# A change to a kernel

A Trainium2 kernel in raw Bass. Each change is traced through the code before it is run; then its result is given, and at the end why.

## The inputs

From the reference program:

~~~python
D_MODEL = 1024
BATCH = 1
SEQ = 1024
DEPTH = 1
MEM_LEN = 256
ROPE_THETA = 10000.0
MAX_POS_OFFSET = 1024
RET_HEADS = 4
RET_DK = 64
RET_DV = 64
RET_CHUNK = 128
RET_W = RET_HEADS * RET_DV
SGU_GROUPS = 4
SGU_DIM = 64
SGU_CHUNK = 128
SGU_W = SGU_GROUPS * SGU_DIM
MLA_HEADS = 8
MLA_Q_RANK = 256
MLA_KV_RANK = 128
MLA_NOPE = 64
MLA_ROPE = 32
MLA_V = 64
MLA_W = MLA_HEADS * MLA_V
ATTN_BLOCK = 128
D_MIX = RET_W + SGU_W + MLA_W
IN_COLS = 4 * RET_W + 2 * SGU_W + MLA_Q_RANK + MLA_KV_RANK + MLA_ROPE
XA_HEADS = 4
XA_DIM = 128
XA_W = XA_HEADS * XA_DIM
N_EXPERTS = 16
N_GROUPS = 4
EXPERTS_PER_GROUP = N_EXPERTS // N_GROUPS
TOP_K = 2
D_EXPERT = 256
DEEPNORM_ALPHA = (2 * DEPTH) ** 0.25
DEEPNORM_BETA = (8 * DEPTH) ** -0.25
LN_EPS = 1e-5
kernel_name = 'hybrid_retention_sgu_mla_moe'
~~~

The reference program's inputs, by name, type and shape:

~~~text
x: float32 [1, 1024, 1024]
mem: float32 [1, 256, 1024]
positions: int32 [1, 1024]
w_in: float32 [1, 1024, 1952]
w_out: float32 [1, 1024, 1024]
sgu_ln_g: float32 [1, 256]
sgu_ln_b: float32 [1, 256]
sgu_w: float32 [1, 4, 128, 128]
sgu_b: float32 [1, 4, 128]
mla_q_norm_g: float32 [1, 256]
mla_w_uq: float32 [1, 256, 768]
mla_kv_norm_g: float32 [1, 128]
mla_w_ukv: float32 [1, 128, 1024]
xa_wq: float32 [1, 1024, 512]
xa_wk: float32 [1, 1024, 512]
xa_wv: float32 [1, 1024, 512]
xa_wo: float32 [1, 512, 1024]
ln_mix_g: float32 [1, 1024]
ln_mix_b: float32 [1, 1024]
ln_xa_g: float32 [1, 1024]
ln_xa_b: float32 [1, 1024]
ln_moe_g: float32 [1, 1024]
ln_moe_b: float32 [1, 1024]
router_w: float32 [1024, 16]
router_bias: float32 [16]
expert_w_gate: float32 [1, 16, 1024, 256]
expert_w_up: float32 [1, 16, 1024, 256]
expert_w_down: float32 [1, 16, 256, 1024]
~~~

## The kernel

This version passes the check below. Parts that the changes do not touch are left out, as marked.

~~~python
import math
import concourse.bass as bass
import numpy as np
from concourse import mybir
f32 = mybir.dt.float32
f32r = mybir.dt.float32r
i32 = mybir.dt.int32
bf16 = mybir.dt.bfloat16
ACT = mybir.ActivationFunctionType
ALU = mybir.AluOpType
AX = mybir.AxisListType
P = 128
S, D = 1024, 1024
NT = S // P
KD = D // P
MEM = 256
RH, RD = 4, 64
RW = RH * RD
SG, SD = 4, 64
SW = SG * SD
MH, NOPE, ROPE, MV = 8, 64, 32, 64
MQ = NOPE + ROPE
QR, KVR = 256, 128
MW = MH * MV
XH, XD = 4, 128
# ... lines 26 to 35 left out
MLA_SCALE = MQ ** -0.5
XA_SCALE = XD ** -0.5
NEG = -1.0e30
CH_QK, CH_VG, CH_UV, CH_LAT = range(4)
CHUNK_W = [2 * RW, 2 * RW, 2 * SW, QR + KVR + ROPE]
CHUNK_AT = [0, 2 * RW, 4 * RW, 4 * RW + 2 * SW]
IN_COLS = sum(CHUNK_W)
C_ID, C_MASK, C_DEC, C_QDEC, C_INNER, C_ST, C_FREQ, C_TRI = 0, 128, 256, 768, 1024, 1280, 1282, 1346
# ... lines 44 to 46 left out
def constants():
    c = np.zeros((P, C_COLS), np.float64)
    r = np.arange(P)
    lg = np.log1p(-(2.0 ** (-5.0 - np.arange(RH))))
    c[:, C_ID:C_ID + P] = np.eye(P)
    c[:, C_MASK:C_MASK + P] = np.where(r[None, :] <= r[:, None], 0.0, NEG)
    for h in range(RH):
        diff = r[None, :] - r[:, None]
        dec = np.where(diff >= 0, np.exp(lg[h] * np.maximum(diff, 0)), 0.0) * RD ** -0.5
        c[:, C_DEC + P * h:C_DEC + P * (h + 1)] = dec
        c[:, C_INNER + RD * h:C_INNER + RD * (h + 1)] = (np.exp(lg[h] * (P - 1 - r)) * RD ** -0.5)[:, None]
        rows = slice(RD * (h % 2), RD * (h % 2) + RD)
        c[rows, C_QDEC + P * (h // 2):C_QDEC + P * (h // 2) + P] = np.exp(lg[h] * (r + 1))[None, :]
        c[rows, C_ST + h // 2] = np.exp(lg[h] * P)
    fr, fm = ((10000.0 ** (-np.arange(0, d, 2, dtype=np.float32) / np.float32(d)).astype(np.float64))
              .astype(np.float32) for d in (RD, ROPE))
# ... lines 63 to 73 left out
def project(nc, k):
# ... lines 75 to 110 left out
    rstd_ready = k.sem("rstd_ready")
# ... lines 112 to 114 left out
    with nc.psum_tensor("unit_ps", [P, 4, 512], f32) as ps, \
            nc.Block() as block:
        units = [(c, t) for c in (CH_QK, CH_LAT, CH_UV, CH_VG) for t in range(NT)]
# ... lines 118 to 132 left out
        def _(sp):
            for c in range(4):
                for s in range(KD):
# ... lines 136 to 145 left out
                    if n == 2:
                        sp.dma_start(k.cst[:], A["cst"]).then_inc(small_loaded, 16)
# ... lines 148 to 159 left out
        def _(act):
# ... lines 161 to 176 left out
            for u, (c, t) in enumerate(units):
# ... lines 178 to 180 left out
                if c == CH_VG:
                    act.activation(k.rv[:, t, :], ps[:, b, 0:RW], ACT.Copy).then_inc(act_part, 1)
                    if t >= 2:
                        act.wait_ge(unit_taken, u - 1)
                    act.activation(xraw[:, t % 2, 0:RW], ps[:, b, RW:2 * RW], ACT.Tanh, scale=0.5).then_inc(act_part, 1)
# ... lines 186 to 194 left out
        def _(pe):
            def part(u, s):
                c, t = units[u]
# ... lines 198 to 214 left out
            for u in range(BANKS, len(units)):
# ... lines 216 to 219 left out
        def _(dve):
            chain = [0]
            def link(ins):
                chain[0] += 1
                ins.then_inc(dve_chain, 1)
                dve.wait_ge(dve_chain, chain[0])
            def split_w(c, s):
# ... lines 227 to 229 left out
                dve.tensor_tensor(wlo[:, s, 0:w], wraw[:, s, 0:w], whi[:, s, 0:w].bitcast(f32), ALU.subtract)\
                   .then_inc(w_lo_done, 1)
            def reduce_angles(s):
# ... lines 233 to 236 left out
                if s == 2:
                    dve.wait_ge(small_loaded, 32)
                    link(dve.tensor_copy(posf[:], posi[:]))
                    freq = k.cst[:, None, C_FREQ:C_FREQ + NF]
                    link(dve.tensor_tensor(ang[:], over(posf[:, :, None], [P, NT, NF]), over(freq, [P, NT, NF]), ALU.mult))
                elif s == 3:
                    link(dve.tensor_scalar(turns[:], ang[:], 1.0 / (2 * math.pi), magic, ALU.mult, ALU.add))
                    link(dve.tensor_scalar(turns[:], turns[:], magic, None, ALU.subtract))
                elif s in (4, 5):
                    for part in ((p1, p2) if s == 4 else (p3,)):
                        link(dve.scalar_tensor_tensor(ang[:], turns[:], -part, ang[:], ALU.mult, ALU.add))
                elif s == 6:
# ... lines 249 to 251 left out
                    dve.tensor_scalar(turns[:], turns[:], math.pi / 2, None, ALU.add).then_inc(angles, 1)
            def prepare_weights():
# ... lines 254 to 258 left out
                dve.tensor_tensor(k.wsg[:], k.wsg[:], over(k.cst[:, None, C_TRI:C_TRI + P], [P, SG, P]), ALU.mult)\
                   .then_inc(k.up_ready, 1)
            for s in range(KD):
                dve.wait_ge(x_hi_done, s + 1)
                dve.tensor_tensor(xlo[:, s, :], xraw[:, s % RAWX, :], xhi[:, s, :].bitcast(f32), ALU.subtract)\
# ... lines 264 to 268 left out
            for u, (c, t) in enumerate(units):
# ... lines 270 to 274 left out
                if c == CH_QK:
# ... lines 276 to 281 left out
                    a4, b4, o4 = (z.rearrange("p (g i f) -> p g i f", i=2, f=32) for z in (ta[:], tb[:], k.qk[:, t, :]))
                    dve.tensor_tensor(o4[:, :, 0, :], a4[:, :, 0, :], b4[:, :, 1, :], ALU.subtract)
                    link(dve.tensor_tensor(o4[:, :, 1, :], b4[:, :, 0, :], a4[:, :, 1, :], ALU.add))
                elif c == CH_LAT:
# ... lines 286 to 289 left out
                    dve.tensor_tensor(k.kr[:, t, 0:16], ta[:, 0:16], tb[:, 16:32], ALU.subtract)
                    link(dve.tensor_tensor(k.kr[:, t, 16:32], tb[:, 0:16], ta[:, 16:32], ALU.add))
                    dve.wait_ge(rstd_ready, t + 1)
# ... lines 293 to 295 left out
                elif c == CH_UV:
# ... lines 297 to 299 left out
                    dve.wait_ge(rstd_ready, NT + t + 1)
                    dve.tensor_scalar(ta[:, 0:SW], ps[:, b, SW:2 * SW], mv[:, 0:1], rs[:, 0:1], ALU.subtract, ALU.mult)\
# ... lines 302 to 304 left out
                    link(dve.tensor_tensor(k.sv[:, t, :], tb[:, 0:SW], bsg[:], ALU.add))
                else:
                    dve.wait_ge(act_part, 3 * NT + 2 * t + 2)
                    dve.scalar_tensor_tensor(k.sg[:, t, :], xraw[:, t % 2, 0:RW], 1.0, ps[:, b, RW:2 * RW], ALU.add, ALU.mult)\
                       .then_inc(unit_taken, 1)
        @block.gpsimd
        def _(pool):
            chain = [0]
            def link(ins):
                chain[0] += 1
                ins.then_inc(pool_chain, 1)
                pool.wait_ge(pool_chain, chain[0])
            link(pool.memset(halfs[:], -0.5))
            for t in range(NT):
                pool.wait_ge(act_part, 2 * t + 2)
                link(pool.tensor_scalar(ssq[:, t, 0:1], ssq[:, t, 0:1], 1.0 / QR, EPS, ALU.mult, ALU.add))
                link(pool.tensor_scalar(ssq[:, t, 1:2], ssq[:, t, 1:2], 1.0 / KVR, EPS, ALU.mult, ALU.add))
                if t:
                    pool.wait_ge(unit_taken, NT + t)
                pool.tensor_tensor(rs[:], ssq[:, t, :], halfs[:], ALU.pow).then_inc(rstd_ready, 1)
            for t in range(NT):
                pool.wait_ge(var_ready, t + 1)
                link(pool.tensor_scalar(mv[:, 1:2], mv[:, 1:2], EPS, None, ALU.add))
                pool.wait_ge(unit_taken, 2 * NT + t)
                pool.tensor_tensor(rs[:, 0:1], mv[:, 1:2], halfs[:, 0:1], ALU.pow).then_inc(rstd_ready, 1)
def prepare(nc, k):
    at, A, cst = k.at, k.dram, k.cst
    lat = at("lat_T", 185, [P, 2, QR + KVR])
    qkt = at("qk_T", 188, [P, 2, 4 * P])
    wuq, wukv, wsg, sgb = k.wuq, k.wukv, k.wsg, k.sgb
    sc = at("ret_scores", 204, [P, RH, P])
    qdt = at("ret_qd", 206, [P, 2 * P])
    mv4 = at("ret_mv", 10.25, [P, RH, 2])
    st4 = at("ret_stat", 10.375, [P, RH, 6])
    rs4 = at("ret_rstd", 10.5, [P, RH])
    half4 = at("ret_half", 10.5625, [P, RH])
    ve4 = at("ret_var", 10.625, [P, RH])
    state = at("ret_state", 10.75, [P, 2, 2 * RD])
    qtok = at("q_tok", 89, [P, 2, MH, MQ])
    ta = at("mla_rope_a", 95, [P, MH, ROPE])
    tb = at("mla_rope_b", 96, [P, MH, ROPE])
    kd = at("ret_kd", 97, [P, 2, RH, RD])
    on = at("ret_on", 99, [P, RH, RD])
    ident = cst[:, C_ID:C_ID + P]
    HD = 4 * MQ
    state_zeroed = k.sem("state_zeroed")
    lat_t = k.sem("lat_t")
    qk_t = k.sem("qk_t")
    v_sum = k.sem("v_sum")
    q_sum = k.sem("q_sum")
    sc_sum = k.sem("sc_sum")
    kv_sum = k.sem("kv_sum")
    out_sum = k.sem("out_sum")
    kn_sum = k.sem("kn_sum")
    q_t = k.sem("q_t")
    lat_copied = k.sem("lat_copied")
    qk_copied = k.sem("qk_copied")
    v_copied = k.sem("v_copied")
    qn_copied = k.sem("qn_copied")
    kn_copied = k.sem("kn_copied")
    qT_copied = k.sem("qT_copied")
    kr_copied = k.sem("kr_copied")
    qd_made = k.sem("qd_made")
# ... lines 368 to 374 stand in the diff
    dve_chain = k.sem("chain2")
# ... lines 376 to 381 stand in the diff
                if t:
                    pe.wait_ge(kr_copied, t)
                pe.transpose(ps[:, 0, 0:P], k.cq[:, t, 0:P], ident)
                pe.transpose(ps[:, 0, P:2 * P], k.cq[:, t, P:2 * P], ident)
                pe.transpose(ps[:, 0, 2 * P:3 * P], k.ckv[:, t, :], ident)
                pe.transpose(ps[0:ROPE, 0, 3 * P:4 * P], k.kr[:, t, :], ident).then_inc(lat_t, 1)
            def ret_T(t):
                if t:
                    pe.wait_ge(qk_copied, t)
                for j in range(4):
                    last = pe.transpose(ps[:, 1, j * P:(j + 1) * P], k.qk[:, t, j * P:(j + 1) * P], ident)
                last.then_inc(qk_t, 1)
            latents_T(0)
            ret_T(0)
            for t in range(NT):
                b = t % 2
                if t == 0:
                    pe.wait_ge(state_zeroed, 1)
                    pe.wait_ge(k.up_ready, 3)
# ... lines 401 to 404 left out
                if t:
                    pe.wait_ge(qT_copied, 2 * t)
# ... lines 407 to 412 left out
                if t:
                    pe.wait_ge(kn_copied, 2 * t)
                    pe.wait_ge(state_made, t)
                for h in (0, 2, 1, 3):
                    r = slice(RD * (h % 2), RD * (h % 2) + RD)
                    q, kk = (qkt[r, b, (j + h // 2) * P:(j + h // 2 + 1) * P] for j in (0, 2))
                    o = ps[:, 5 + h % 2, (h % 2) * 2 * P + (h // 2) * P:(h % 2) * 2 * P + (h // 2 + 1) * P]
                    last = pe.matmul(o, kk, q, start=True, stop=True)
                last.then_inc(sc_sum, 1)
                if t:
                    pe.wait_ge(out_taken, t)
                for g in range(SG):
                    pe.matmul(ps[:, 7, RW + g * SD:RW + (g + 1) * SD], wsg[:, g, :],
                              k.sv[:, t, g * SD:(g + 1) * SD], start=True, stop=True)
                pe.wait_ge(sc_decayed, t + 1)
                pe.wait_ge(qd_made, t + 1)
                for j in range(2):
                    pe.matmul(ps[:, 7, j * P:(j + 1) * P], qdt[:, j * P:(j + 1) * P], state[:, j, :], start=True, stop=False)
                    for h in (2 * j, 2 * j + 1):
# ... lines 432 to 444 stand in the diff
                    last = pe.matmul(ps[:, 5, j * P:(j + 1) * P], wukv[:, j * P:(j + 1) * P],
                                     lat[:, b, QR:QR + KVR], start=True, stop=True)
                last.then_inc(kn_sum, 1)
                pe.wait_ge(q_rotated, t + 1)
                for h in range(MH):
                    last = pe.transpose(ps[0:MQ, 3 + h // 4, (h % 4) * P:(h % 4 + 1) * P], qtok[:, b, h, :], ident)
                last.then_inc(q_t, 1)
        @block.scalar
        def _(act):
            def copy_latents(t):
                act.wait_ge(lat_t, t + 1)
                act.activation(lat[:, t % 2, :], ps[:, 0, 0:QR + KVR], ACT.Copy).then_inc(lat_copied, 1)
                act.wait_ge(qk_t, t + 1)
                if t >= 2:
                    act.wait_ge(qd_made, t - 1)
                act.activation(qkt[:, t % 2, :], ps[:, 1, :], ACT.Copy).then_inc(qk_copied, 1)
            copy_latents(0)
            for t in range(NT):
                tok = slice(t * P, (t + 1) * P)
                act.wait_ge(v_sum, t + 1)
                act.activation(k.v[:, t, :], ps[:, 2, :], ACT.Copy).then_inc(v_copied, 1)
                act.wait_ge(q_sum, t + 1)
                act.activation(qtok[:, t % 2, :, 0:NOPE].rearrange("p (j h) d -> p j h d", j=2),
                               ps[:, 3:5, 0:HD].rearrange("p j (h d) -> p j h d", d=MQ)[:, :, :, 0:NOPE], ACT.Copy)\
                   .then_inc(qn_copied, 1)
                if t + 1 < NT:
                    copy_latents(t + 1)
                act.wait_ge(kn_sum, t + 1)
                for j in range(2):
                    act.activation(k.kT[0:NOPE, j:MH:2, tok],
# ... lines 475 to 481 stand in the diff
        @block.vector
        def _(dve):
            chain = [0]
            def link(ins):
                chain[0] += 1
                ins.then_inc(dve_chain, 1)
                dve.wait_ge(dve_chain, chain[0])
            dve.memset(state[:], 0.0).then_inc(state_zeroed, 1)
            for t in range(NT):
                b = t % 2
                tok = slice(t * P, (t + 1) * P)
                dve.wait_ge(lat_copied, t + 1)
                dve.tensor_copy(k.kT[NOPE:MQ, :, tok], over(ps[0:ROPE, 0:1, 3 * P:4 * P], [ROPE, MH, P]))\
                   .then_inc(kr_copied, 1)
                dve.wait_ge(qk_copied, t + 1)
                if t:
                    dve.wait_ge(out_sum, t)
                dve.tensor_tensor(qdt[:], qkt[:, b, 0:2 * P], cst[:, C_QDEC:C_QDEC + 2 * P], ALU.mult).then_inc(qd_made, 1)
                dve.wait_ge(sc_sum, t + 1)
                decay = cst[:, C_DEC:C_DEC + RH * P].rearrange("p (h n) -> p h n", n=P)
                for j in range(2):
                    last = dve.tensor_tensor(sc[:, j:RH:2, :], ps[:, 5 + j, 2 * P * j:2 * P * (j + 1)].rearrange("p (h n) -> p h n", n=P),
                                             decay[:, j:RH:2, :], ALU.mult)
                last.then_inc(sc_decayed, 1)
                dve.wait_ge(qn_copied, t + 1)
                x = ps[:, 3:5, 0:HD].rearrange("p j (h d) -> p j h d", d=MQ)[:, :, :, NOPE:MQ]
                for j in range(2):
                    cb, sb_ = (over(z[:, t:t + 1, 32:64], [P, 4, ROPE]) for z in (k.cos, k.sin))
                    dve.tensor_tensor(ta[:, 4 * j:4 * j + 4, :], x[:, j], cb, ALU.mult)
                    last = dve.tensor_tensor(tb[:, 4 * j:4 * j + 4, :], x[:, j], sb_, ALU.mult)
                link(last)
                if t >= 2:
                    dve.wait_ge(q_t, t - 1)
                dve.tensor_tensor(qtok[:, b, :, NOPE:NOPE + 16], ta[:, :, 0:16], tb[:, :, 16:32], ALU.subtract)
                dve.tensor_tensor(qtok[:, b, :, NOPE + 16:MQ], tb[:, :, 0:16], ta[:, :, 16:32], ALU.add).then_inc(q_rotated, 1)
                dve.wait_ge(out_sum, t + 1)
                for h in range(RH):
                    last = dve.bn_stats(st4[:, h, :], ps[:, 7, h * RD:(h + 1) * RD])
                link(last)
                for h in range(RH):
                    last = dve.bn_aggr(mv4[:, h, :], st4[:, h, :])
                last.then_inc(var_ready, 1)
# ... lines 524 to 544 stand in the diff
            def link(ins):
                chain[0] += 1
                ins.then_inc(pool_chain, 1)
                pool.wait_ge(pool_chain, chain[0])
            link(pool.memset(half4[:], -0.5))
# ... lines 550 to 557 stand in the diff
                    pool.wait_ge(out_taken, t)
                pool.tensor_tensor(rs4[:], ve4[:], half4[:], ALU.pow).then_inc(rstd_ready, 1)
def attend(nc, k):
    at, A, cst = k.at, k.dram, k.cst
    prob = at("prob", 12, [P, 2, 2, 4 * P])
    probT = at("prob_T", 20, [P, 2, 2, 4 * P])
    nmx = at("neg_max", 28, [P, 2, 2])
    rsum = at("row_sum", 28.0625, [P, NT, MH])
    rinv = at("row_inv", 28.5, [P, NT, MH])
# ... lines 567 to 572 stand in the diff
    p_t = k.sem("p_t")
    pT_copied = k.sem("pT_copied")
    pT_copied_act = k.sem("pT_copied_act")
# ... lines 576 to 587 stand in the diff
            for t in range(SLOTS // P):
                sp.dma_start(k.xs_dram[t * P:(t + 1) * P, :], zeros[:]).then_inc(k.rows_zeroed, 16)
                sp.dma_start(k.z_dram[t * P:(t + 1) * P, :], zeros[:, 0:D]).then_inc(k.rows_zeroed, 16)
        def parts(u):
            i, h = units[u]
            return [(h, 0, i + 1), (h + 1, 0, i + 1)] if i < 4 else [(h, 0, 4), (h, 4, i + 1)]
        @block.tensor
        def _(pe):
            def scores(u):
                i = units[u][0]
                if u >= 2:
                    pe.wait_ge(exps, 2 * (u - 1))
                for j, (h, a, z) in enumerate(parts(u)):
                    last = pe.matmul(sps[:, u % 2, j, 0:(z - a) * P], k.qT[0:MQ, h, i * P:(i + 1) * P], k.kT[0:MQ, h, a * P:z * P],
                                     start=True, stop=True)
                last.then_inc(scored, 1)
            def turn(u):
                pe.wait_ge(exps, 2 * (u + 1))
                for j, (h, a, z) in enumerate(parts(u)):
                    if u:
                        pe.wait_ge(pT_copied if j == 0 else pT_copied_act, u)
                    for m in range(z - a):
                        last = pe.transpose(tps[:, j, m * P:(m + 1) * P], prob[:, u % 2, j, m * P:(m + 1) * P], ident)
                    last.then_inc(p_t, 1)
            def values(u):
                i, h0 = units[u]
                pe.wait_ge(pT_copied, u + 1)
# ... lines 615 to 620 stand in the diff
                                         k.v[:, m, h * MV:(h + 1) * MV], start=(m == 0), stop=(m == i))
                last.then_inc(pv_done, 1)
            n = len(units)
            for u in range(n + 2):
                if u < n:
                    scores(u)
                if 0 <= u - 2:
                    values(u - 2)
                if 0 <= u - 1 < n:
                    turn(u - 1)
        @block.scalar
        def _(act):
            for u in range(len(units) + 1):
                if u < len(units):
                    i, h = units[u]
                    act.wait_ge(max_ready, u + 1)
                    if u >= 2:
                        act.wait_ge(p_t, 2 * (u - 1))
                    if i < 4:
                        for j in range(2):
# ... lines 641 to 644 left out
                                       sps[:, u % 2].rearrange("p j n -> p (j n)")[:, 0:(i + 1) * P], ACT.Exp,
                                       bias=nmx[:, u % 2, 0:1], accum_out=rsum[:, i, h:h + 1]).then_inc(exps, 2)
                if u >= 1:
                    v = u - 1
                    _, a, z = parts(v)[1]
                    act.wait_ge(p_t, 2 * (v + 1))
                    if v >= 2:
                        act.wait_ge(pv_done, v - 1)
                    act.activation(probT[:, v % 2, 1, 0:(z - a) * P], tps[:, 1, 0:(z - a) * P], ACT.Copy).then_inc(pT_copied_act, 1)
        @block.vector
        def _(dve):
            chain = [0]
            def link(ins):
                chain[0] += 1
                ins.then_inc(dve_chain, 1)
                dve.wait_ge(dve_chain, chain[0])
            def take(i):
                dve.wait_ge(pv_done, units.index((i + 1, 0)) if i + 1 < NT else len(units))
                link(dve.reciprocal(rinv[:, i, :], rsum[:, i, :]))
# ... lines 664 to 670 stand in the diff
                    s = sps[:, u % 2].rearrange("p j n -> p (j n)")
                    d = sps[:, u % 2, :, i * P:(i + 1) * P] if i < 4 else s[:, None, i * P:(i + 1) * P]
                    link(dve.tensor_tensor(d, d, over(cst[:, None, C_MASK:C_MASK + P], [P, d.shape[1], P]), ALU.add))
                    if u >= 2:
                        dve.wait_ge(exps, 2 * (u - 1))
                    if i < 4:
                        dve.tensor_reduce(nmx[:, u % 2, :], sps[:, u % 2, :, 0:(i + 1) * P], AX.X, ALU.max, negate=True).then_inc(max_ready, 1)
                    else:
                        dve.tensor_reduce(nmx[:, u % 2, 0:1], s[:, 0:(i + 1) * P], AX.X, ALU.max, negate=True).then_inc(max_ready, 1)
                if u >= 1:
                    v = u - 1
                    _, a, z = parts(v)[0]
                    dve.wait_ge(p_t, 2 * v + 1)
                    if v >= 2:
                        dve.wait_ge(pv_done, v - 1)
                    dve.tensor_copy(probT[:, v % 2, 0, 0:(z - a) * P], tps[:, 0, 0:(z - a) * P]).then_inc(pT_copied, 1)
                    if units[v][0] and v == units.index((units[v][0], 0)) + 1:
                        take(units[v][0] - 1)
            take(NT - 1)
# ... lines 690 to 692 left out
def mix_out(nc, k):
    at, A, cst = k.at, k.dram, k.cst
# ... lines 695 to 701 left out
    st = at("ln1_st", 201.625, [P, 2, 6])
# ... lines 703 to 705 left out
    ident = cst[:, C_ID:C_ID + P]
# ... lines 707 to 716 left out
    var_ready, rstd_ready = k.sem("ln1_var"), k.sem("ln1_rstd")
    dve_chain, pool_chain = k.sem("chain4"), k.sem("pool_chain4")
    with nc.psum_tensor("mixT_ps", [P, 2, 2, 512], f32) as tps, \
            nc.psum_tensor("mix_acc", [P, 2, 2, 512], f32) as acc, \
# ... lines 721 to 736 left out
        def _(pe):
            def turn(t):
                if t >= 2:
                    pe.wait_ge(m_lo, t - 1)
                for j in range(KD):
                    src = k.mixA if j < 4 else k.mixB
# ... lines 743 to 746 left out
            for t in range(NT):
# ... lines 748 to 752 left out
                for s in range(KD):
# ... lines 754 to 756 left out
                    for j in range(2):
                        o, c = acc[:, t % 2, j, :], slice(512 * j, 512 * j + 512)
# ... lines 759 to 786 left out
        def _(dve):
            chain = [0]
            def link(ins):
                chain[0] += 1
                ins.then_inc(dve_chain, 1)
                dve.wait_ge(dve_chain, chain[0])
            def rest(t):
                dve.wait_ge(m_hi, t + 1)
                dve.tensor_tensor(mlo[:, t % 2].rearrange("p s c -> p (s c)"), tps[:, t % 2].rearrange("p j c -> p (j c)"),
                                  mhi[:, t % 2].rearrange("p s c -> p (s c)").bitcast(f32), ALU.subtract).then_inc(m_lo, 1)
            def norm(t):
                dve.wait_ge(rstd_ready, t + 1)
                link(dve.scalar_tensor_tensor(tmp[:], x1[:, t, 0:D], mv[:, t % 2, 0:1], g[:], ALU.subtract, ALU.mult))
                link(dve.scalar_tensor_tensor(x1[:, t, 0:D], tmp[:], rs[:, t % 2:t % 2 + 1], b[:], ALU.mult, ALU.add))
            rest(0)
            for s in range(KD):
                dve.wait_ge(w_hi, s + 1)
                dve.tensor_tensor(wlo[:, s, :], wraw[:, s, :], whi[:, s, :].bitcast(f32), ALU.subtract).then_inc(w_lo, 1)
            dve.wait_ge(loaded, 160)
            for t in range(NT):
# ... lines 807 to 809 left out
                dve.scalar_tensor_tensor(x1[:, t, 0:D], x1[:, t, 0:D], ALPHA, acc[:, t % 2].rearrange("p j c -> p (j c)"), ALU.mult, ALU.add)\
                   .then_inc(taken, 1)
                dve.wait_ge(taken, t + 1)
                for j in range(2):
                    last = dve.bn_stats(st[:, j, :], x1[:, t, 512 * j:512 * j + 512])
                link(last)
                dve.bn_aggr(mv[:, t % 2, :], st[:].rearrange("p j c -> p (j c)")).then_inc(var_ready, 1)
# ... lines 817 to 819 left out
            for s in range(KD):
                dve.wait_ge(q_hi, s + 1)
                dve.tensor_tensor(k.wq_lo[:, s, :], rawq[:, s, :], k.wq_hi[:, s, :].bitcast(f32), ALU.subtract)
# ... lines 823 to 826 left out
        def _(pool):
            chain = [0]
            def link(ins):
                chain[0] += 1
                ins.then_inc(pool_chain, 1)
                pool.wait_ge(pool_chain, chain[0])
            link(pool.memset(half[:], -0.5))
            for t in range(NT):
                pool.wait_ge(var_ready, t + 1)
                link(pool.tensor_scalar(mv[:, t % 2, 1:2], mv[:, t % 2, 1:2], EPS, None, ALU.add))
                pool.tensor_tensor(rs[:, t % 2:t % 2 + 1], mv[:, t % 2, 1:2], half[:], ALU.pow).then_inc(rstd_ready, 1)
def cross_attend(nc, k):
    at, A, cst = k.at, k.dram, k.cst
# ... lines 840 to 844 left out
    qT = at("xqT", 87, [P, XH, P])
# ... lines 846 to 856 left out
    st = at("ln2_st", 201.625, [P, 2, 6])
# ... lines 858 to 891 left out
    ident = cst[:, C_ID:C_ID + P]
# ... lines 893 to 895 left out
    q_sum, q_taken, q_t, qT_taken = k.sem("xq_sum"), k.sem("xq_taken"), k.sem("xq_t"), k.sem("xqT_taken")
# ... lines 897 to 900 left out
    var_ready, rstd_ready = k.sem("ln2_var"), k.sem("ln2_rstd")
# ... lines 902 to 905 left out
    with nc.psum_tensor("x_tps", [P, 2, 512], f32) as tps, nc.psum_tensor("x_qps", [P, 512], f32) as qps, \
            nc.psum_tensor("x_sps", [P, 2, 512], f32) as sps, nc.psum_tensor("x_ops", [P, 512], f32) as ops, \
            nc.psum_tensor("x_acc", [P, 2, 512], f32) as acc, nc.Block(no_gpsimd_drain=True) as block:
        place_ps = [sps[:, 0, 0:4 * NE], qps[:, 128:128 + 2 * NE], qps[:, 192:192 + 2 * NE]]
        first_ps = [sps[:, 0, 0:2 * CAP], sps[:, 1, 0:2 * CAP], ops[:, 0:2 * CAP], acc[:, 0, 0:2 * CAP]]
# ... lines 911 to 926 left out
        def _(pe):
# ... lines 928 to 946 left out
            def turn_queries(t):
# ... lines 948 to 950 left out
                last.then_inc(q_t, 1)
            def scores(t):
# ... lines 953 to 955 left out
                for h in range(XH):
                    last = pe.matmul(sps[:, h // 2, (h % 2) * MEM:(h % 2 + 1) * MEM], qT[:, h, :], k.xkT[:, h, :], start=True, stop=True)
# ... lines 958 to 965 left out
            def values(t):
# ... lines 967 to 971 left out
                for h in range(XH):
                    for m in range(2):
                        last = pe.matmul(ops[:, h * P:(h + 1) * P], k.xv[:, m, h * XD:(h + 1) * XD], probT[:, 2 * h + m, :],
# ... lines 975 to 1009 left out
            def outputs(t):
# ... lines 1011 to 1016 left out
                for s in range(XH):
                    for j in range(2):
                        o, c = acc[:, j, :], slice(512 * j, 512 * j + 512)
# ... lines 1020 to 1083 left out
        def _(act):
# ... lines 1085 to 1098 left out
            for t in range(NT + 1):
# ... lines 1100 to 1107 left out
                if t < NT:
                    act.wait_ge(q_t, t + 1)
                    act.activation(qT[:].rearrange(flat), qps[:], ACT.Copy).then_inc(qT_taken, 1)
                if t:
# ... lines 1112 to 1114 left out
                    act.activation(ohi[:].rearrange(flat), ops[:], ACT.Copy).then_inc(o_hi, 1)
# ... lines 1116 to 1139 left out
        def _(dve):
            chain = [0]
            def link(ins):
                chain[0] += 1
                ins.then_inc(dve_chain, 1)
                dve.wait_ge(dve_chain, chain[0])
            def x_rest(t):
                dve.wait_ge(x_hi, t + 1)
                dve.tensor_tensor(xlo[:].rearrange(flat), tps[:].rearrange(flat), xhi[:].rearrange(flat).bitcast(f32), ALU.subtract)\
                   .then_inc(x_lo, 1)
            def residual(t):
                dve.wait_ge(summed, t + 1)
                dve.scalar_tensor_tensor(x1[:, t, 0:D], x1[:, t, 0:D], ALPHA, acc[:].rearrange(flat), ALU.mult, ALU.add).then_inc(taken, 1)
                dve.wait_ge(taken, t + 1)
                for j in range(2):
                    last = dve.bn_stats(st[:, j, :], x1[:, t, 512 * j:512 * j + 512])
                link(last)
                dve.bn_aggr(mv[:, t % 2, :], st[:].rearrange(flat)).then_inc(var_ready, 1)
            def norm(t):
                if t == 0:
                    dve.wait_ge(loaded, 48)
                dve.wait_ge(rstd_ready, t + 1)
                link(dve.scalar_tensor_tensor(tmp[:], x1[:, t, 0:D], mv[:, t % 2, 0:1], g[:], ALU.subtract, ALU.mult))
                dve.scalar_tensor_tensor(x1[:, t, 0:D], tmp[:], rs[:, t % 2:t % 2 + 1], b[:], ALU.mult, ALU.add).then_inc(x2_made, 1)
                dve.wait_ge(x2_made, t + 1)
            def rank_of(out, b, v):
# ... lines 1166 to 1172 left out
                link(dve.tensor_reduce(out, b.rearrange("p j n i -> p n i j"), AX.X, ALU.add))
            def rank_experts(n):
                lo, hi = BATCHES[n]
                t = slice(lo, hi)
                dve.wait_ge(neg_done, hi)
                link(dve.tensor_scalar(neg_exp[:, t, :], neg_exp[:, t, :], 1.0, None, ALU.add))
                link(dve.reciprocal(score[:, t, :], neg_exp[:, t, :]))
                link(dve.tensor_tensor(bia[:, t, :], score[:, t, :], over(rb[:, None, :], [P, hi - lo, NE]), ALU.add))
# ... lines 1181 to 1186 left out
                link(dve.tensor_reduce(gsum[:, t, :].rearrange("p t g -> p (t g)"), p, AX.X, ALU.add))
            def choose(n):
                lo, hi = BATCHES[n]
                t = slice(lo, hi)
# ... lines 1191 to 1196 left out
                link(dve.tensor_reduce(den[:, t], gate[:, t, :], AX.X, ALU.add))
# ... lines 1198 to 1201 left out
            def number(n):
                lo, hi = BATCHES[n]
                t = slice(lo, hi)
# ... lines 1205 to 1207 left out
                link(dve.tensor_tensor(val[:, t, :], at_row, over(base[:].rearrange("p g e -> p (g e)")[:, None, :], [P, hi - lo, NE]), ALU.add))
# ... lines 1209 to 1214 left out
                link(dve.tensor_reduce(code[:, t, 1], val[:, t, :], AX.X, ALU.add))
                link(dve.tensor_tensor(code[:, t, 1], code[:, t, 1], code[:, t, 0], ALU.subtract))
                link(dve.tensor_scalar(none[:, t, :], code[:, t, :], 0.5, float(NOWHERE + 1), ALU.is_lt, ALU.mult))
                link(dve.scalar_tensor_tensor(k.slot[:, t, :], code[:, t, :], -1.0, none[:, t, :], ALU.add, ALU.add))
                dve.tensor_copy(x1[:, t, R_HIGH], k.slot[:, t, 0])
                dve.tensor_scalar(x1[:, t, R_LOW], k.slot[:, t, 1], float(-NOWHERE), None, ALU.add).then_inc(slots_made, 1)
# ... lines 1221 to 1225 left out
            for t in range(NT + 1):
                if t:
                    dve.wait_ge(o_hi, t)
                    dve.tensor_tensor(olo[:].rearrange(flat), ops[:], ohi[:].rearrange(flat).bitcast(f32), ALU.subtract)\
# ... lines 1230 to 1245 left out
                if t == 0:
# ... lines 1247 to 1249 left out
                    for s in range(XH):
                        dve.wait_ge(w_hi, s + 1)
                        dve.tensor_tensor(k.xwo_lo[:, s, :], rawo[:, s, :], k.xwo_hi[:, s, :].bitcast(f32), ALU.subtract).then_inc(w_lo, 1)
# ... lines 1253 to 1266 left out
            link(dve.tensor_tensor(over_cap[:], sel[:], fits[:], ALU.subtract))
            link(dve.tensor_reduce(den[:, 0:1], over_cap[:], AX.XY, ALU.add))
# ... lines 1269 to 1275 left out
        def _(pool):
            chain = [0]
            def link(ins):
                chain[0] += 1
                ins.then_inc(pool_chain, 1)
                pool.wait_ge(pool_chain, chain[0])
# ... lines 1282 to 1294 left out
            pool.tensor_copy(tri[:], cst[:, C_TRI:C_TRI + P]).then_inc(consts_made, 1)
# ... lines 1296 to 1300 left out
            for t in range(NT):
# ... lines 1302 to 1304 left out
                link(pool.tensor_scalar(mv[:, t % 2, 1:2], mv[:, t % 2, 1:2], EPS, None, ALU.add))
                pool.tensor_tensor(rs[:, t % 2:t % 2 + 1], mv[:, t % 2, 1:2], half[:], ALU.pow).then_inc(rstd_ready, 1)
# ... lines 1307 to 1309 left out
def experts(nc, k):
    at, A, cst = k.at, k.dram, k.cst
# ... lines 1312 to 1338 left out
    ident = cst[:, C_ID:C_ID + P]
# ... lines 1340 to 1360 left out
    with nc.psum_tensor("rowsT_ps", [P, 3, 512], f32) as tps, nc.psum_tensor("h_ps", [P, 2, 512], f32) as hps, \
            nc.psum_tensor("y_ps", [P, 3, 512], f32) as yps, nc.Block(no_gpsimd_drain=True) as block:
# ... lines 1363 to 1390 left out
        def _(pool):
# ... lines 1392 to 1402 left out
            def read_fields(col, n, b):
# ... lines 1404 to 1407 left out
                pool.tensor_scalar(ids[:, b], where[:], float(NOWHERE), None, ALU.add).then_inc(ids_read, 1)
# ... lines 1409 to 1416 left out
            def step(n, h, e, b, last):
# ... lines 1418 to 1424 left out
                pool.tensor_scalar(sq[:], sq[:], 1.0 / D, EPS / ALPHA ** 2, ALU.mult, ALU.add).then_inc(var_made, 1)
# ... lines 1426 to 1437 left out
        def _(pe):
# ... lines 1439 to 1448 left out
            def step(n, h, e, b, last):
                pe.wait_ge(x_done, n(1, 1))
                pe.wait_ge(gu_loaded[b], h(16, 16))
                for m in range(2):
                    pe.wait_ge(hmul, n(2, m + 1))
                    for gu in range(2):
                        w = slice(gu * DE + m * P, gu * DE + (m + 1) * P)
# ... lines 1456 to 1518 left out
        def _(dve):
            k.any_over["dve"] = dve.value_load(k.over_flag[0:1, 0:1], min_val=0, max_val=2 * S)
            def split_down(b, n):
                for s in range(4):
                    dve.wait_ge(dn_hi_done, n(4, s + 1))
                    dve.tensor_tensor(dn_lo[:, b, s, :], dn_raw[:, s, :], dn_hi[:, b, s, :].bitcast(f32), ALU.subtract).then_inc(dn_lo_done, 1)
# ... lines 1525 to 1527 left out
            def put_out(n):
                dve.wait_ge(rstd_made, n(1, 1))
                dve.wait_ge(out_free, n(1, 1))
                for c in range(2):
                    r = slice(0, ROWS[c])
                    dve.scalar_tensor_tensor(o[c][:], tmp[c][:], rs[r, c:c + 1], b_[r, :], ALU.mult, ALU.add).then_inc(out_made, 1)
# ... lines 1534 to 1546 left out
            def step(n, h, e, b, last):
                for m in range(2):
# ... lines 1549 to 1551 left out
                    dve.tensor_tensor(hlo[:, m, :], hh[:, m, :], hhi[:, m, :].bitcast(f32), ALU.subtract).then_inc(hlo_done, 1)
# ... lines 1553 to 1559 left out
                for u, (c, j) in enumerate(UNITS):
                    r, f = slice(0, ROWS[c]), slice(512 * j, 512 * j + 512)
                    dve.wait_ge(ysum, n(4, u + 9))
                    dve.scalar_tensor_tensor(z[c][:, f], yps[r, BANK[u], :], wgt[r, b, c:c + 1], rows[b][r, c, f], ALU.mult, ALU.add,
                                             accum_out=zsum[r, c, j:j + 1]).then_inc(z_made, 1)
                for c in range(2):
                    r = slice(0, ROWS[c])
                    dve.wait_ge(z_made, n(4, 2 * c + 6))
                    dve.scalar_tensor_tensor(nmean[r, c:c + 1], zsum[r, c, 0:1], zsum[r, c, 1:2], share[r, :], ALU.add, ALU.mult).then_inc(mean_made, 1)
                for c in range(2):
                    r = slice(0, ROWS[c])
                    dve.wait_ge(mean_made, n(2, c + 1))
                    dve.wait_ge(out_made, n(2, c + 1))
                    dve.scalar_tensor_tensor(tmp[c][:], z[c][:], nmean[r, c:c + 1], g[r, :], ALU.add, ALU.mult).then_inc(centred, 1)
# ... lines 1574 to 1581 left out
def overflow(nc, k):
    at, A, cst = k.at, k.dram, k.cst
# ... lines 1584 to 1591 left out
    ident = cst[:, C_ID:C_ID + P]
# ... lines 1593 to 1600 left out
    st, mv, rs, half = at("ov_st", 92, [P, 2, 6]), at("ov_mv", 92.125, [P, 2]), at("ov_rs", 92.25, [P, 1]), at("ov_half", 92.375, [P, 1])
# ... lines 1602 to 1610 left out
    with nc.psum_tensor("ovT_ps", [P, 2, 512], f32) as tps, nc.psum_tensor("ov_h_ps", [P, 512], f32) as hps, \
            nc.psum_tensor("ov_y_ps", [P, 2, 512], f32) as yps, nc.Block(no_gpsimd_drain=True) as block:
# ... lines 1613 to 1678 left out
        def _(dve):
            with dve.If(k.any_over["dve"] > 0):
# ... lines 1681 to 1685 left out
                def tile(n, e, t):
# ... lines 1687 to 1694 left out
                    dve.tensor_tensor(x, x, ysb[:], ALU.add).then_inc(added, 1)
# ... lines 1696 to 1700 left out
                for t in range(NT):
                    x = x2[:, t, 0:D]
                    for j in range(2):
                        last = dve.bn_stats(st[:, j, :], x2[:, t, 512 * j:512 * j + 512])
                    last.then_inc(chain, 1)
                    dve.wait_ge(chain, 4 * t + 1)
                    dve.bn_aggr(mv[:], st[:].rearrange("p j c -> p (j c)")).then_inc(chain, 1)
                    dve.wait_ge(chain, 4 * t + 2)
                    dve.tensor_scalar(mv[:, 1:2], mv[:, 1:2], EPS / ALPHA ** 2, None, ALU.add).then_inc(var_made, 1)
                    dve.scalar_tensor_tensor(tmp[:], x, mv[:, 0:1], g[:], ALU.subtract, ALU.mult).then_inc(chain, 1)
                    dve.wait_ge(chain, 4 * t + 3)
                    dve.wait_ge(rstd_made, t + 1)
                    dve.scalar_tensor_tensor(x, tmp[:], rs[:], b_[:], ALU.mult, ALU.add).then_inc(out_made, 1)
                    dve.wait_ge(out_made, t + 1)
                    dve.sem_inc(chain, 1)
def program(nc, A, upto=99):
# ... lines 1717 to 1719 left out
    k.sem = nc.alloc_semaphore
    k.cst = at("constants", 0, [P, C_COLS])
    k.sin = at("sin", 6, [P, NT, NF])
    k.cos = at("cos", 8, [P, NT, NF])
    k.qk = at("qk", 12, [P, NT, 2 * RW])
    k.rv = at("rv", 28, [P, NT, RW])
    k.sg = at("sg", 36, [P, NT, RW])
# ... lines 1727 to 1731 left out
    k.mixA = at("mix_ret_sgu", 73, [P, NT, RW + SW])
    k.mixB = at("mix_mla", 89, [P, NT, MW])
    k.kT = at("mla_kT", 105, [P, MH, S])
    k.qT = at("mla_qT", 137, [P, MH, S])
    k.v = at("mla_v", 169, [P, NT, MW])
    k.w_out_raw, k.w_out_loaded = at("w_out_raw", 30, [P, KD, D]), k.sem("w_out_loaded")
    k.wuq = at("w_uq", 192, [P, QR // P, MH * MQ])
# ... lines 1739 to 1745 left out
    k.xwo_hi, k.xwo_lo = at("xwo_hi", 137, [P, XH, D], f32r), at("xwo_lo", 153, [P, XH, D], f32r)
    k.memT = at("memT", 73, [P, KD, MEM])
    k.xkT, k.xv = at("xkT", 12, [P, XH, MEM]), at("xv", 16, [P, 2, XW])
    k.xs_dram = nc.dram_tensor("slot_rows", [SLOTS, ROW], f32).ap()
    k.z_dram = nc.dram_tensor("slot_sums", [SLOTS, D], f32).ap()
    k.rows_scattered, k.rows_zeroed = k.sem("rows_scattered"), k.sem("rows_zeroed")
    k.slot = at("slots", 11, [P, NT, 2], i32)
    k.any_over = {}
    k.over_flag = at("over_flag", 11.0625, [1, 1], i32)
    k.comb_over = at("combine_over", 11.125, [P, NT, NE])
    k.xgT, k.xgT_made = at("xgT", 137, [P, KD, CAP]), k.sem("first_xgT_made")
    k.e_gu = at("e_gate_up", 105, [P, 2, KD, 512])
    k.e_dn = at("e_down_raw", 89, [P, 4, 512])
    k.gu_loaded, k.dn_loaded = [k.sem("gate_up_loaded_even"), k.sem("gate_up_loaded_odd")], k.sem("down_loaded")
    k.g3, k.b3 = at("ln3_g", 97, [P, D]), at("ln3_b", 101, [P, D])
    k.gains_loaded = k.sem("ln3_gains_loaded")
    phases = [project, prepare, attend, mix_out, cross_attend, experts, overflow]
    used = []
    for i, f in enumerate(phases[:upto]):
# ... lines 1765 to 1775 stand in the diff
            xa_wq, xa_wk, xa_wv, xa_wo,
            ln_mix_g, ln_mix_b, ln_xa_g, ln_xa_b, ln_moe_g, ln_moe_b,
            router_w, router_bias, expert_w_gate, expert_w_up, expert_w_down):
    c = np.ascontiguousarray
    a = {}
    a["cst"] = constants()
    a["x"] = c(x[0])
    a["xT"] = c(np.transpose(x[0]).reshape(KD, P, S))
    a["positions"] = c(positions.reshape(NT, P).T)
    a["w_in"] = c(w_in[0])
    a["sgu_ln_g"], a["sgu_ln_b"] = c(sgu_ln_g), c(sgu_ln_b)
    a["q_norm_g"] = c(mla_q_norm_g.reshape(QR // P, P).T)
    a["kv_norm_g"] = c(mla_kv_norm_g.reshape(1, P).T)
    a["w_uq"] = c(mla_w_uq[0])
    kv = mla_w_ukv[0].reshape(KVR, MH, 2, NOPE)
    a["w_ukv"] = c(kv.transpose(0, 2, 1, 3).reshape(KVR, 2 * MW))
    a["sgu_bT"] = c(sgu_b[0].T)
    a["sgu_wT"] = c(sgu_w[0].transpose(2, 0, 1))
    a["w_out"] = c(w_out[0])
# ... lines 1795 to 1812 left out
~~~

## The check

Each version is built for the chip and then run in the instruction-level simulator with its race detector on. The run must end, and the outputs must be finite and agree with the reference within bounds. A version can fail by a data race, a semaphore race, a deadlock, NaN or inf, wrong values, a read of memory that it has not written, or a refusal by the build. The simulator fills memory that was never written with NaN and refuses most reads of bytes that still belong to an earlier tile. The race detector takes semaphore waits and drains, with what follows from them, as order. Queue order serves between TensorE's matmuls and transposes, except in the row-tile case below; on another engine it does not order a compute instruction's write after an earlier compute instruction's read, whatever the distance. It also counts as data races, when nothing orders them, two engines on one PSUM bank and 32-partition quadrant, reads included; two matmuls from different row tiles of one tiling mode into one bank and quadrant; and two Pool instructions in which different Q7 cores both read or both write the same 16 partitions, the cores being counted from each operand's start partition. A wait on an engine's compute instruction covers its earlier compute instructions. Most reads of SBUF or PSUM bytes last written under another tensor's name are refused, padding included.

## Change 1, to the kernel above

~~~diff
--- before.py
+++ after.py
@@ -368,7 +368,7 @@
     sc_decayed = k.sem("sc_decayed")
     q_rotated = k.sem("q_rotated")
     var_ready = k.sem("var_ready2")
-    rstd_ready = k.sem("rstd_ready2")
+    rstd_ready = k.ret_rstd_ready = k.sem("rstd_ready2")
     out_taken = k.sem("out_taken")
     state_made = k.sem("state_made")
     kd_made = k.sem("kd_made")
@@ -376,6 +376,7 @@
     pool_chain = k.sem("pool_chain2")
     with nc.psum_tensor("banks2", [P, 8, 512], f32) as ps, \
             nc.Block() as block:
+        k.ret_last = on, mv4, rs4, ps
         @block.tensor
         def _(pe):
             def latents_T(t):
@@ -432,13 +433,13 @@
                         last = pe.matmul(ps[:, 7, h * RD:(h + 1) * RD], sc[:, h, :], k.rv[:, t, h * RD:(h + 1) * RD],
                                          start=False, stop=(h == 2 * j + 1))
                 last.then_inc(out_sum, 1)
-                pe.wait_ge(kd_made, t + 1)
-                for j in range(2):
-                    last = pe.matmul(ps[:, 6, j * P:(j + 1) * P],
-                                     kd[:, b, 2 * j:2 * j + 2, :].rearrange("p h d -> p (h d)"),
-                                     k.rv[:, t, j * P:(j + 1) * P], start=True, stop=True)
-                last.then_inc(kv_sum, 1)
                 if t + 1 < NT:
+                    pe.wait_ge(kd_made, t + 1)
+                    for j in range(2):
+                        last = pe.matmul(ps[:, 6, j * P:(j + 1) * P],
+                                         kd[:, b, 2 * j:2 * j + 2, :].rearrange("p h d -> p (h d)"),
+                                         k.rv[:, t, j * P:(j + 1) * P], start=True, stop=True)
+                    last.then_inc(kv_sum, 1)
                     latents_T(t + 1)
                     ret_T(t + 1)
                 for j in range(4):
@@ -475,7 +476,7 @@
                                    ps[NOPE * j:NOPE * (j + 1), 5, :].rearrange("p (h t) -> p h t", t=P), ACT.Copy)\
                        .then_inc(kn_copied, 1)
                 act.wait_ge(q_t, t + 1)
-                for j in range(2):
+                for j in range(2 if t + 1 < NT else 1):
                     act.activation(k.qT[0:MQ, 4 * j:4 * j + 4, tok],
                                    ps[0:MQ, 3 + j, :].rearrange("p (h t) -> p h t", t=P), ACT.Copy, scale=MLA_SCALE)\
                        .then_inc(qT_copied, 1)
@@ -524,21 +525,26 @@
                 for g in range(SG):
                     dve.scalar_tensor_tensor(k.mixA[:, t, RW + g * SD:RW + (g + 1) * SD], ps[:, 7, RW + g * SD:RW + (g + 1) * SD],
                                              sgb[:, g:g + 1], k.su[:, t, g * SD:(g + 1) * SD], ALU.add, ALU.mult)
-                dve.wait_ge(kv_sum, t + 1)
-                for h in range(RH):
-                    r = slice(RD * (h % 2), RD * (h % 2) + RD)
-                    blk = ps[r, 6, (h // 2) * P + RD * (h % 2):(h // 2) * P + RD * (h % 2) + RD]
-                    st = state[r, h // 2, r]
-                    last = dve.scalar_tensor_tensor(st, st, cst[r, C_ST + h // 2:C_ST + h // 2 + 1], blk, ALU.mult, ALU.add)
-                last.then_inc(state_made, 1)
-                dve.wait_ge(rstd_ready, t + 1)
-                for h in range(RH):
-                    last = dve.tensor_scalar(on[:, h, :], ps[:, 7, h * RD:(h + 1) * RD], mv4[:, h, 0:1], rs4[:, h:h + 1],
-                                             ALU.subtract, ALU.mult)
-                last.then_inc(out_taken, 1)
-                dve.wait_ge(out_taken, t + 1)
-                link(dve.scalar_tensor_tensor(k.mixA[:, t, 0:RW], on[:].rearrange("p h d -> p (h d)"), 0.5, k.sg[:, t, :],
-                                              ALU.mult, ALU.mult))
+                if t + 1 < NT:
+                    dve.wait_ge(kv_sum, t + 1)
+                    for h in range(RH):
+                        r = slice(RD * (h % 2), RD * (h % 2) + RD)
+                        blk = ps[r, 6, (h // 2) * P + RD * (h % 2):(h // 2) * P + RD * (h % 2) + RD]
+                        st = state[r, h // 2, r]
+                        last = dve.scalar_tensor_tensor(st, st, cst[r, C_ST + h // 2:C_ST + h // 2 + 1], blk, ALU.mult, ALU.add)
+                    last.then_inc(state_made, 1)
+                    dve.wait_ge(rstd_ready, t + 1)
+                    for h in range(RH):
+                        last = dve.tensor_scalar(on[:, h, :], ps[:, 7, h * RD:(h + 1) * RD], mv4[:, h, 0:1], rs4[:, h:h + 1],
+                                                 ALU.subtract, ALU.mult)
+                    last.then_inc(out_taken, 1)
+                    dve.wait_ge(out_taken, t + 1)
+                    link(dve.scalar_tensor_tensor(k.mixA[:, t, 0:RW], on[:].rearrange("p h d -> p (h d)"), 0.5, k.sg[:, t, :],
+                                                  ALU.mult, ALU.mult))
+                else:
+                    dve.wait_ge(q_t, NT)
+                    dve.tensor_scalar(k.qT[0:MQ, 4:8, tok], ps[0:MQ, 4, :].rearrange("p (h t) -> p h t", t=P), MLA_SCALE, None, ALU.mult)\
+                       .then_inc(qT_copied, 1)
         @block.gpsimd
         def _(pool):
             chain = [0]
@@ -550,8 +556,9 @@
             for t in range(NT):
                 if t >= 2:
                     pool.wait_ge(kv_sum, t - 1)
-                pool.tensor_tensor(kd[:, t % 2].rearrange("p h d -> p (h d)"), k.qk[:, t, RW:2 * RW],
-                                   cst[:, C_INNER:C_INNER + RW], ALU.mult).then_inc(kd_made, 1)
+                if t + 1 < NT:
+                    pool.tensor_tensor(kd[:, t % 2].rearrange("p h d -> p (h d)"), k.qk[:, t, RW:2 * RW],
+                                       cst[:, C_INNER:C_INNER + RW], ALU.mult).then_inc(kd_made, 1)
                 pool.wait_ge(var_ready, t + 1)
                 link(pool.tensor_scalar(ve4[:, :, None], mv4[:, :, 1:2], EPS, None, ALU.add))
                 if t:
@@ -567,6 +574,7 @@
     zeros = at("zeros", 185, [P, ROW])
     ident = cst[:, C_ID:C_ID + P]
     units = [(i, h) for i in range(NT) for h in range(0, MH, 2 if i < 4 else 1)]
+    older = len(k.used)
     scored = k.sem("scored")
     max_ready = k.sem("max_ready")
     exps = k.sem("exps")
@@ -576,12 +584,16 @@
     pv_done = k.sem("pv_done")
     o_taken = k.sem("o_taken")
     dve_chain, zeroed = k.sem("chain3"), k.sem("zeroed")
+    ret_normed, ret_gated = k.sem("ret_normed"), k.sem("ret_gated")
+    on, mv4, rs4, ret_ps = k.ret_last
+    nc.clear_and_free_semaphores([s for s in k.used[:older] if s is not k.ret_rstd_ready])
     with nc.psum_tensor("s_ps", [P, 2, 2, 512], f32) as sps, \
             nc.psum_tensor("t_ps", [P, 2, 512], f32) as tps, \
             nc.psum_tensor("o_ps", [P, 2, 512], f32) as ops, \
             nc.Block() as block:
         @block.sync
         def _(sp):
+            sp.wait_ge(ret_gated, 1)
             for s in range(KD):
                 sp.dma_start(k.w_out_raw[:, s, :], A["w_out"][s * P:(s + 1) * P, :]).then_inc(k.w_out_loaded, 16)
             sp.wait_ge(zeroed, 1)
@@ -615,6 +627,8 @@
                 pe.wait_ge(pT_copied_act, u + 1)
                 if h0 == 0 and i >= 2:
                     pe.wait_ge(o_taken, i - 1)
+                if u == units.index((1, 0)):
+                    pe.wait_ge(ret_normed, 1)
                 for j, (h, a, z) in enumerate(parts(u)):
                     for m in range(a, z):
                         last = pe.matmul(ops[:, i % 2, h * MV:(h + 1) * MV], probT[:, u % 2, j, (m - a) * P:(m - a + 1) * P],
@@ -664,7 +678,18 @@
                 dve.tensor_tensor(k.mixB[:, i, :].rearrange("p (h d) -> p h d", d=MV),
                                   ops[:, i % 2, :].rearrange("p (h d) -> p h d", d=MV),
                                   over(rinv[:, i, :, None], [P, MH, MV]), ALU.mult).then_inc(o_taken, 1)
+            def end_retention():
+                dve.wait_ge(k.ret_rstd_ready, NT)
+                for h in range(RH):
+                    last = dve.tensor_scalar(on[:, h, :], ret_ps[:, 7, h * RD:(h + 1) * RD], mv4[:, h, 0:1], rs4[:, h:h + 1],
+                                             ALU.subtract, ALU.mult)
+                last.then_inc(ret_normed, 1)
+                dve.wait_ge(ret_normed, 1)
+                dve.scalar_tensor_tensor(k.mixA[:, NT - 1, 0:RW], on[:].rearrange("p h d -> p (h d)"), 0.5, k.sg[:, NT - 1, :],
+                                         ALU.mult, ALU.mult).then_inc(ret_gated, 1)
             for u in range(len(units) + 1):
+                if u == 2:
+                    end_retention()
                 if u < len(units):
                     i, h = units[u]
                     dve.wait_ge(scored, u + 1)
@@ -1765,11 +1790,8 @@
         def sem(name):
             used.append(nc.alloc_semaphore(name))
             return used[-1]
-        k.sem = sem
+        k.sem, k.used = sem, used
         f(nc, k)
-        if i == 1:
-            nc.clear_and_free_semaphores(used)
-            nc.all_engine_barrier()
     return k
 def layouts(x, mem, positions, w_in, w_out, sgu_ln_g, sgu_ln_b, sgu_w, sgu_b,
             mla_q_norm_g, mla_w_uq, mla_kv_norm_g, mla_w_ukv,
~~~

### Trace

1. The hunks, in order.
- a: `rstd_ready2` gets the second name `k.ret_rstd_ready`.
- b: `k.ret_last` keeps `on`, `mv4`, `rs4` and the PSUM tensor `banks2`.
- c: PE skips `kd_made`, the bank 6 matmuls and `kv_sum` at t = 7.
- d: ACT copies only bank 3 to `k.qT` heads 0:4 at t = 7.
- e: DVE at t = 7 skips the state update, the normalisation and the gate, and copies bank 4 to `k.qT` heads 4:8.
- f: Pool skips `kd` at t = 7.
- g, h: `older`, semaphores `ret_normed` and `ret_gated`, and a clear of the older semaphores except `rstd_ready2`.
- i: SP waits on `ret_gated` before its DMAs.
- j: PE waits on `ret_normed` in one `values`.
- k: `end_retention` on DVE at u = 2; it reads bank 7, `mv4`, `rs4`, `on`, `k.sg` and writes `on`, `k.mixA`.
- l: the clear and `all_engine_barrier` after `prepare` are removed.

2. Hunks c and f. Can every remaining wait be met? `kd_made` now ends at 7 and PE waits for t + 1 at t = 0..6, so 1..7. `kv_sum` ends at 7; DVE waits 1..7 and Pool waits t - 1, so 1 at t = 2 and 6 at t = 7. `state_made` and `out_taken` end at 7; PE and Pool wait for t, at most 7. All are reachable. The wait that leaves PE at t = 7 is `kd_made` 8. What follows it is the bank 5 matmuls. Their earlier readers are covered by `kn_copied` 14 and `sc_decayed` 8, both passed earlier in the trip. The state after chunk 7 has no reader, since the `state` matmul of trip t uses the update of trip t - 1.

3. Hunks d and e, the split copy. ACT reads `ps[0:MQ, 3, :]` and DVE reads `ps[0:MQ, 4, :]`, which are different banks. ACT's neighbouring reads in that trip are bank 5, and its read of `ps[:, 3:5, ...]` is finished at `qn_copied` 8, which DVE has waited for. The transposes for h = 4..7 write bank 3 + h // 4 = 4, and `last.then_inc(q_t, 1)` brings `q_t` to 8. The Trainium skill, PSUM — Partial Sum Buffer, states that matmuls complete in program order, so `dve.wait_ge(q_t, NT)` covers all eight. Shapes are [96, 4, 128] on both sides from partition 0, with one PSUM input and an immediate. The scale is the same `MLA_SCALE`.

4. Two engines now increment `qT_copied`. Can the DVE increment satisfy a wait meant for ACT's? The highest wait is 2t = 14 at t = 7. DVE's increment follows `q_t` 8, which PE issues after passing that wait. Increments 15 and 16 have no waiter, so no wait is ambiguous.

5. Waits that leave DVE at t = 7: `kv_sum` 8, `rstd_ready` 8, `out_taken` 8 and one `link`. The work left in that trip after `var_ready` 8 is the four SGU writes to `k.mixA[:, 7, 256:512]`, which read bank 7 after `out_sum` 8, and the `k.qT` copy. Neither touches `rs4`, `on` or `state`. Pool's last `pow` waits `out_taken` 7 and raises `rstd_ready` to 8.

6. Hunk k, the reads. `dve.wait_ge(k.ret_rstd_ready, NT)` is met by that eighth increment, and the clear list excludes this semaphore by identity. It orders `rs4` directly. It orders `mv4` and bank 7 through `var_ready` 8 and `out_sum` 8. The earlier read of `on` at t = 6 ended in a `link`. Bank 7 columns 0:256 were last written by PE under the name `banks2` and are read under it. `on` is written and, after `dve.wait_ge(ret_normed, 1)`, read under `ret_on`. The handle `ret_ps` is used after its `with` has closed; whether the builder objects is not decided by the printed lines, and the Trainium skill does not say.

7. Which new PSUM tensor lies on bank 7? `s_ps` takes four banks, `t_ps` two, `o_ps` two, eight in all. In declaration order these are 0–3, 4–5 and 6–7, so `ops[:, 1]` is bank 7; the allocator's order is not printed, and hunk j is written for this one. `units` holds four units for each i < 4, so `units.index((1, 0))` is 4. `values(0..3)` write `ops[:, 0]`, bank 6. `values(4)` is the first write to `ops[:, 1]` and stands behind `pe.wait_ge(ret_normed, 1)`. That increment is on the last of the four DVE reads and covers the earlier three. ACT touches only `sps` and `tps`. DVE's own read of `ops[:, 1]` in `take(1)` follows `pv_done` 8.

8. SBUF overlap in `attend`, taking the `at` offsets as KiB per partition (`k.qk` at 12 with 16 KiB ends at `k.rv`, 28, which agrees).
- `k.sg[:, 7]` is 43–44, inside `w_out_raw`, 30–62. The DMAs that overwrite it follow `sp.wait_ge(ret_gated, 1)`, and the gate instruction makes that increment.
- `on` is 99–100, inside `k.mixB`, 89–105, tile 5 (99–101). `take(5)` writes it on DVE. Queue order alone does not serve, but the mask `link` at u = 2, directly after `end_retention`, waits on a later DVE instruction and so covers the read of `on`.
- `mv4` (10.25) and `rs4` (10.5) lie below `prob` (12–20), `probT` (20–28) and `nmx`, `rsum`, `rinv` (28–28.75).
- `k.mixA[:, 7, 0:RW]` is 87–88, below `k.mixB`, and its reader is in `mix_out`. `zeros` at 185 is far from all five operands.

9. Deadlock in `attend`? DVE reaches u = 2 after `scored` 2 and `p_t` 1. PE issues `scores(0)`, `scores(1)`, `turn(0)` with no wait on the new semaphores; its wait on `ret_normed` comes at loop u = 6. `end_retention` waits only on a count from the previous phase and on itself. SP is merely delayed. The chain has no cycle.

10. Hunks g, h and l. Is the clear ordered? It is emitted at the same point as before, after `prepare`'s block and ahead of `attend`'s, so its order against earlier waits and increments rests on the block's end. The lowering of that end is not printed. What is lost is the barrier after the clear. `attend`'s semaphores are all allocated before the clear line, so none reuses a freed id, and `used[:older]` holds none of them. `k.w_out_loaded` and `k.rows_zeroed` come from `nc.alloc_semaphore` directly and are not in `used`. No printed instruction of `attend` names a cleared semaphore. The freed ids return at the earliest in `mix_out`, past the end of `attend`'s block. The live count afterwards grows by three; the total cannot be formed from the printed lines.

11. Weighing. No printed line gives an unordered access, an unreachable count or changed arithmetic. The riskiest new access is the late read of `banks2` bank 7 under `ops[:, 1]`, closed by `pe.wait_ge(ret_normed, 1)` at unit 4, and next the read of `k.sg[:, 7]`, closed by `sp.wait_ge(ret_gated, 1)`. The remaining risks lie in unprinted behaviour: a refusal of the closed PSUM handle, and the ordering of the clear without its barrier. The version is expected to pass.

Verdict before the run: it passes the check (chance of passing: 68 in 100).

### Result

The version passed the check. It also gave the right result on a Trainium2 chip.

## Why change 1 passed

A near version read memory that it had not written, or went out of bounds:

~~~text
RuntimeError: Attempt to read data for psum tensor o_ps (id: 5) accessed memory that's potentially conflicting with
  - banks2 (line 378, 
~~~

From that version to this one:

~~~diff
--- before.py
+++ after.py
@@ -348,5 +348,4 @@
     ident = cst[:, C_ID:C_ID + P]
     HD = 4 * MQ
-    k.ret_last = on, mv4, rs4
     state_zeroed = k.sem("state_zeroed")
     lat_t = k.sem("lat_t")
@@ -378,4 +377,5 @@
     with nc.psum_tensor("banks2", [P, 8, 512], f32) as ps, \
             nc.Block() as block:
+        k.ret_last = on, mv4, rs4, ps
         @block.tensor
         def _(pe):
@@ -586,5 +586,5 @@
     dve_chain, zeroed = k.sem("chain3"), k.sem("zeroed")
     ret_normed, ret_gated = k.sem("ret_normed"), k.sem("ret_gated")
-    on, mv4, rs4 = k.ret_last
+    on, mv4, rs4, ret_ps = k.ret_last
     nc.clear_and_free_semaphores([s for s in k.used[:older] if s is not k.ret_rstd_ready])
     with nc.psum_tensor("s_ps", [P, 2, 2, 512], f32) as sps, \
@@ -682,5 +682,5 @@
                 dve.wait_ge(k.ret_rstd_ready, NT)
                 for h in range(RH):
-                    last = dve.tensor_scalar(on[:, h, :], ops[:, 1, h * RD:(h + 1) * RD], mv4[:, h, 0:1], rs4[:, h:h + 1],
+                    last = dve.tensor_scalar(on[:, h, :], ret_ps[:, 7, h * RD:(h + 1) * RD], mv4[:, h, 0:1], rs4[:, h:h + 1],
                                              ALU.subtract, ALU.mult)
                 last.then_inc(ret_normed, 1)
~~~

The most fragile access is the late read of the last retention output in `end_retention`. Those bytes, bank 7 columns 0:256, were last written by PE in `prepare` under the name `banks2`. The check's own rule decides the case: most reads of bytes last written under another tensor's name are refused, and the message shows that this one was.

The near version read them as `ops[:, 1, h * RD:(h + 1) * RD]`. Nothing has written `ops[:, 1]` at that point, because its first writer, `values(4)`, stands behind `pe.wait_ge(ret_normed, 1)`, which this read itself raises. The message names exactly that pair: a read of `o_ps` conflicting with `banks2`.

The passing version carries the old handle across with `k.ret_last = on, mv4, rs4, ps` and reads `ret_ps[:, 7, h * RD:(h + 1) * RD]`, so writer and reader share one name. The later read of `ops[:, 1]` in `take(1)` is accepted because `values(4..7)` write all 512 columns under `o_ps` first.

Order comes from the code: `dve.wait_ge(k.ret_rstd_ready, NT)` before the read, `ret_normed` before the overwrite, `sp.wait_ge(ret_gated, 1)` before the DMAs over `k.sg`. Both forms likely address the same physical bank, so the refusal looks like a matter of names; no chip run of the near version is shown.

The trace in hindsight. Step 6 decided it: bank 7 was written and read under `banks2`, with step 7 supplying `units.index((1, 0))` = 4 and the `ret_normed` wait. Step 7 rested on a guess at the allocator's order; the near message confirms only that `o_ps` overlaps `banks2`, and the pass is consistent with `ops[:, 1]` on bank 7. Step 8 inferred the unit of the `at` offsets, and step 10 leaned on the unprinted block end. The result settles both doubts of step 11: the builder accepted `ret_ps` after its `with` closed, and the clear without the barrier raised no semaphore race.

To carry over. When a read of PSUM is deferred into a later phase that allocates new tensors over the same banks, check that it uses the name under which the bytes were last written, and that the first write under the new name is ordered after that read, for example by a wait on a semaphore raised by it or by a later compute instruction of its engine.
